# A change to a kernel

A Trainium2 kernel in Tile. Each change is traced through the code before it is run; then its result is given, and at the end why.

## The inputs

From the reference program:

~~~python
D_MODEL = 1024
BATCH = 1
SEQ = 1024
DEPTH = 1
DEC_BATCH = 8
DEC_SEQ = 1
PAST_LEN = 2048
PAGE_SIZE = 128
D_MIX = D_MODEL
M_WIDTH = D_MIX // 2
M_HEADS = 4
M_HD = M_WIDTH // M_HEADS
M_CHUNK = 128
A_WIDTH = D_MIX - M_WIDTH
A_HEADS = 8
A_HD = A_WIDTH // A_HEADS
A_KV = 2
A_GROUP = A_HEADS // A_KV
A_KVW = A_KV * A_HD
CMP_LEN = 32
CMP_STRIDE = 16
SLC_BLOCK = 64
N_SEL = 16
SLC_Q_BLK = 64
WINDOW = 512
Q_BLK = 128
N_BUCKETS = 32
MAX_DIST = 128
LN_EPS = 1e-5
ATT_SCALE = A_HD ** -0.5
DEEPNORM_ALPHA = (2.0 * DEPTH) ** 0.25
DEEPNORM_BETA = (8.0 * DEPTH) ** -0.25
IN_SPLITS = (M_WIDTH,) * 5 + (M_HEADS, M_HEADS) + (A_WIDTH,) + (A_KVW,) * 6 + (3 * A_HEADS, A_WIDTH)
D_IN = sum(IN_SPLITS)
F_GATE_OFF = 5 * M_WIDTH + M_HEADS
kernel_name = 'hymba_mlstm_nsa_deepnorm_step'
~~~

The reference program's inputs, by name, type and shape:

~~~text
x_prompt: float32 [1, 1024, 1024]
x_sample: float32 [8, 1, 1024]
cache_cmp_kv: float32 [1, 160, 128, 2, 2, 64]
cache_slc_kv: float32 [1, 160, 128, 2, 2, 64]
cache_win_kv: float32 [1, 8, 512, 2, 2, 64]
state_mlstm_C: float32 [1, 8, 4, 128, 128]
state_mlstm_n: float32 [1, 8, 4, 128]
state_mlstm_m: float32 [1, 8, 4]
page_table: int32 [8, 16]
c_prompt: float32 [1, 1024]
c_sample: float32 [8, 1024]
rel_bias: float32 [32, 8]
w_ada: float32 [1, 1024, 3072]
b_ada: float32 [1, 3072]
w_in: float32 [1, 1024, 4384]
b_in: float32 [1, 4384]
m_norm_g: float32 [1, 512]
cmp_pe: float32 [1, 2, 32, 64]
cmp_w1: float32 [1, 2, 32, 64, 64]
cmp_b1: float32 [1, 2, 64]
cmp_w2: float32 [1, 2, 64, 64]
w_out: float32 [1, 1024, 1024]
b_out: float32 [1, 1024]
ln_g: float32 [1, 1024]
ln_b: float32 [1, 1024]
~~~

## The kernel

This version passes the check below. Parts that the changes do not touch are left out, as marked.

~~~python
from contextlib import ExitStack
import numpy as np
import concourse.bass as bass
import concourse.bacc as bacc
import concourse.tile as tile
from concourse import mybir
F32 = mybir.dt.float32
F32R = mybir.dt.float32r
I32 = mybir.dt.int32
AF = mybir.ActivationFunctionType
ALU = mybir.AluOpType
AX = mybir.AxisListType
PSUM = bass.MemoryType.PSUM
DRAM = bass.MemoryType.DRAM
SEQ, D, DB = 1024, 1024, 8
NT = SEQ + DB
# ... lines 17 to 20 left out
COL = dict(qm=0, km=512, vm=1024, om=1536, zm=2048, im=2560, fm=2564, qa=2568, ck=3080, cv=3208,
# ... lines 22 to 32 left out
def shape_constants():
# ... lines 34 to 40 left out
    live = r < 16
# ... lines 42 to 49 left out
    mk = np.zeros((128, 2))
    mk[p[live], h[live] // 4] = 1.0
    a["mkv"] = mk
# ... lines 53 to 96 left out
class Plan:
# ... lines 98 to 179 left out
    def note(self, kind, op, a, kw):
# ... lines 181 to 186 left out
        for o in outs:
            ins.pop(next(i for i, x in enumerate(ins) if x is o))
# ... lines 189 to 236 left out
class Lanes:
    def __init__(self, plan):
        self.plan, self.lanes, self.flags = plan, [], set()
    def add(self, rank, gen, flag=None):
        self.lanes.append([rank, 0.0, None, gen, flag])
        self.lanes.sort(key=lambda l: l[0])
# ... lines 243 to 245 left out
    def run(self):
        p = self.plan
        while self.lanes:
            now = p.clock["PE"] + SLACK
            live = [l for l in self.lanes if l[2] is None or l[2] in self.flags]
# ... lines 251 to 255 left out
            except StopIteration:
                self.lanes.remove(best)
                if best[4]:
                    self.flags.add(best[4])
# ... lines 260 to 272 left out
def build(ctx, tc, I, O, dbg=None):
    nc = tc.nc
    plan = Plan()
    V, S, G = Engine(plan, "DVE", nc.vector), Engine(plan, "ACT", nc.scalar), Engine(plan, "POOL", nc.gpsimd)
    T, Q = Engine(plan, "PE", nc.tensor), Engine(plan, "DMA", nc.sync)
    lanes = Lanes(plan)
    flags = lanes.flags
    cp = ctx.enter_context(tc.tile_pool(name="cp", bufs=1))
    rp = ctx.enter_context(tc.tile_pool(name="rp", bufs=1))
    pp = ctx.enter_context(tc.tile_pool(name="pp", bufs=1, space=PSUM))
    dp = ctx.enter_context(tc.tile_pool(name="dp", bufs=1, space=DRAM))
    NR, NH = 40, 12
    ctx.enter_context(tc.manual_schedule())
    def R(shape, name, dt=F32):
        return rp.tile(shape, dt, name=name, tag="R", bufs=NR)
    def W(shape, name, tag, bufs, dt=F32):
        return rp.tile(shape, dt, name=name, tag=tag, bufs=bufs)
    def H(shape, name, dt=F32):
        return rp.tile(shape, dt, name=name, tag="H", bufs=NH)
    def C(shape, name, dt=F32):
        return cp.tile(shape, dt, name=name)
    owner, held = [None] * 8, [False] * 8
# ... lines 295 to 315 left out
    def dma(out, in_, eng=None):
        return (eng or Q).dma_start(out, in_)
# ... lines 318 to 320 left out
    def store(out, in_, flag=None):
        def later():
            yield [in_]
            dma(out, in_)
        lanes.add(-1, later(), flag)
# ... lines 326 to 342 left out
    dma(pti, bass.AP(tensor=pt.tensor, offset=pt.offset, ap=[[8, 16], [0, 8], [1, 8]]))
# ... lines 344 to 346 left out
    G.iota(io, pattern=[[0, 4]], base=0, channel_multiplier=1)
    V.tensor_scalar(io, io, 7, None, op0=ALU.bitwise_and)
# ... lines 349 to 356 left out
    def gather(pool, b, q, name):
        t = R([128, 4, 2, 2, 64], name)
        G.indirect_dma_start(out=t.rearrange("p r k c d -> p (r k c d)"), out_offset=None, in_=pool,
                             in_offset=bass.IndirectOffsetOnAxis(ap=idx[:, b, q:q + 1], axis=0))
        return t
    def rsqrt_steps(dst, var, n, eps, rows=slice(0, 128), eng=None):
        E = eng or V
        v = W([128, 4], "rs_v", "rs_v", 4)[rows, :n]
        y = W([128, 4], "rs_y", "rs_y", 4, I32)[rows, :n]
        t = W([128, 4], "rs_t", "rs_t", 4)[rows, :n]
# ... lines 367 to 389 left out
    def sooner(*engines):
        engines = [e if isinstance(e, tuple) else (e, 0.0) for e in engines]
        return min(engines, key=lambda e: plan.clock[e[0].kind] + e[1])[0]
    def copy(dst, src, *engines):
        e = sooner(*(engines or (S, V)))
# ... lines 395 to 398 left out
    def split(hi, lo, src, *engines):
        S.activation(hi, src, AF.Copy)
        sooner(*(engines or (G,))).tensor_tensor(lo, src, fb(hi), op=ALU.subtract)
    x_p = I["x_prompt"][0]
    xt, wada = {}, {}
    def x_load(b):
        x = xt[b] = R([128, 1024], "xt")
        dma(x, x_p[128 * b:128 * b + 128])
        flags.add("xt%d" % b)
    def ada_fetch(i):
        flags.add("wada%d" % i)
# ... lines 410 to 434 left out
    def w1_split():
        for c in range(2):
# ... lines 437 to 441 left out
            sooner((V, 1.2), (G, 2.3)).tensor_tensor(w1l[c], w1[c], fb(w1h[c]), op=ALU.subtract)
    cst = C([128, 1], "cst")
    def compress_const():
        yield [pe_raw]
        ps = yield from bank("tp")
# ... lines 447 to 451 left out
        ps = yield from bank("oo", True)
# ... lines 453 to 458 left out
        for c in range(2):
            r = slice(64 * c, 64 * c + 64)
            tmp = W([128, 1], "cst_t", "cst_t", 1)
# ... lines 462 to 469 left out
        V.tensor_scalar(u, u, 0.044715, 1.0, op0=ALU.mult, op1=ALU.add)
        V.tensor_tensor(u, u, x, op=ALU.mult)
        yield
        S.activation(u, u, AF.Tanh, scale=0.7978845608028654)
        V.scalar_tensor_tensor(dst, u, 1.0, x, op0=ALU.add, op1=ALU.mult)
# ... lines 475 to 479 left out
    def fetch(s):
        if s < 16 and s not in fetched:
            fetched.append(s)
            b0, q = 2 * (s // 4), s % 4
            raws[s] = [gather(cmp_pool, b0 + i, q, "pg") for i in range(2)]
    def compress():
        acc = [(yield from bank("sc", True)), (yield from bank("sc", True))]
        pgx = {}
        def permute():
            for s in range(16):
                if s > 1:
                    yield from done("pg%d" % (s - 2))
                pgx[s] = []
                for raw in raws.pop(s):
# ... lines 494 to 499 left out
                if s < AG or "h3" in flags:
                    fetch(s + 2)
                for _ in range(AP):
                    if stage:
                        stage.pop(0)()
                flags.add("pgx%d" % s)
# ... lines 506 to 517 left out
        def product(s, c, kv, hi, lo):
            for a in range(2):
                k = 2 * (s % 4) + a
                m = slice(a * 256, a * 256 + 256)
# ... lines 522 to 530 left out
        def step(s, c, kv, hi, lo):
# ... lines 532 to 534 left out
            if c and kv and s % 4 == 3:
# ... lines 536 to 538 left out
                for c in range(2):
                    r = slice(64 * c, 64 * c + 64)
# ... lines 541 to 549 left out
        for s in range(16):
            yield from done("pgx%d" % s)
            yield pgx[s]
            for c in range(2):
                for kv in range(2):
                    pend.append((yield from turn(s, c, kv)))
                    if len(pend) > 2:
                        yield from step(*pend.pop(0))
            pgx.pop(s)
            flags.add("pg%d" % s)
        while pend:
            yield from step(*pend.pop(0))
# ... lines 562 to 566 left out
        ps = yield from bank("oo")
        for kv in range(2):
# ... lines 569 to 571 left out
        ps = yield from bank("oo")
# ... lines 573 to 577 left out
    def halve(dst, src):
        if sooner(S, V) is S:
# ... lines 580 to 587 left out
        V.scalar_tensor_tensor(st9, st9, 1.0, craw, op0=ALU.add, op1=ALU.mult)
        V.memset(csT, 0.0)
        yield
        ps = yield from bank("oo")
# ... lines 592 to 596 left out
    mgd = dp.tile([128, 1024], F32, name="mgd")
    def ada(part):
# ... lines 599 to 628 left out
        if part == 2:
            store(mgd, modg.pop(part), "mgd")
# ... lines 631 to 635 left out
        ps = yield from bank("tp", True)
# ... lines 637 to 643 left out
    def ln_stats(x, mv, rows):
        st = W([128, 2, 6], "lnst", "lnst", 2)[rows]
# ... lines 646 to 651 left out
    def x_norm(q):
        hs = slice(2 * q, 2 * q + 2)
        for b in (2 * q, 2 * q + 1):
            yield from done("xt%d" % b)
            yield [xt[b]]
            ln_stats(xt[b], mvp[:, b, :], slice(0, 128))
# ... lines 658 to 663 left out
    def h_units(q):
        m = slice(256 * q, 256 * q + 256)
        for k in range(0, 8, 2):
# ... lines 667 to 675 left out
            for x in range(2):
                p, sc_, sh = ps[:, 256 * x:256 * x + 256], modT[:, 1, k + x, 8:9], modT[:, 0, k + x, 8:9]
                if sooner((V, 0.45), (S, 0.45)) is S:
# ... lines 679 to 683 left out
            if k == 6:
                flags.add("hk")
# ... lines 686 to 688 left out
            for x in range(2):
                sooner((V, 0.35), (G, 0.7)).tensor_tensor(hl[k + x][:, m], hf[:, x], fb(hh[k + x][:, m]), op=ALU.subtract)
            yield 0
    xs = R([8, 1024], "xs")
    def sample_h():
        mvs = C([8, 2], "mvs")
        ln_stats(xs, mvs, slice(0, 8))
        rss = C([8, 1], "rss")
        yield
        rsqrt(rss, mvs[:, 1:2], 1, 1e-5, slice(0, 8), eng=G)
# ... lines 699 to 701 left out
        ps = yield from bank("oo", True)
        for k in range(8):
            T.transpose(ps[:, 8 * k:8 * k + 8], xs[:, 128 * k:128 * k + 128], ident[0:8, 0:8])
        hs = H([128, 8, 8], "hs")
        yield
        V.tensor_tensor(hs, ps[:, 0:64].rearrange("p (k b) -> p k b", k=8), modT[:, 1, :, 0:8], op=ALU.mult)
        free(ps)
        V.tensor_tensor(hs, hs, modT[:, 0, :, 0:8], op=ALU.add)
        yield
        yield from done("hk")
        for k in range(8):
            S.activation(hh[k][:, SEQ:NT], hs[:, k], AF.Copy)
        yield
        for k in range(8):
            (G if k % 2 else V).tensor_tensor(hl[k][:, SEQ:NT], hs[:, k], fb(hh[k][:, SEQ:NT]), op=ALU.subtract)
    w_in = I["w_in"][0]
    TI = {"qm": 0, "km": 4, "vm": 8, "om": 12, "zm": 16, "qa": 20, "ck": 24, "cv": 25, "sk": 26, "sv": 27, "wk": 28,
# ... lines 719 to 727 stand in the diff
            return
        name, t = order[i]
        wf = wfs[i] = R([128, 8, 128], "wf")
        cols = [(COL["im"], 8), (COL["ga"], 24)] if name == "g" else [(COL[name] + 128 * t, 128)]
        used = 0
        for c0, n in cols:
            dma(wf[:, :, used:used + n], w_in[:, c0:c0 + n].rearrange("(k p) c -> p k c", p=128))
            used += n
    def w_split(i):
        if i >= len(order):
            return
        wf = wfs.pop(i)
        wh, wl = [R([128, 8, 128], x, F32R) for x in ("wh", "wl")]
        n = 32 if order[i][0] == "g" else 128
        split(wh[:, :, 0:n], wl[:, :, 0:n], wf[:, :, 0:n])
        if n == 32:
            V.tensor_copy(wh[:, :, 32:64], fb(wl)[:, :, 0:32])
# ... lines 745 to 752 left out
        ps = yield from bank("oo")
# ... lines 754 to 756 left out
    def done(*names):
        for n in names:
            if n not in flags:
                yield n
# ... lines 761 to 766 left out
    def begin():
# ... lines 768 to 778 left out
        for _ in range(AH):
            stage.pop(0)()
# ... lines 781 to 785 left out
        for q in range(4):
            yield from done("x%d" % q)
            yield from h_units(q)
            flags.add("h%d" % q)
# ... lines 790 to 799 left out
    def in_proj(i, evac, then=None):
# ... lines 801 to 806 left out
        wh, wl = whl.pop(i)
        w_fetch(i + 1)
        for x, (c0, w) in enumerate(CH):
# ... lines 810 to 812 left out
            m = slice(c0, c0 + w)
            for k in range(8):
                if order[i][0] == "g":
# ... lines 816 to 852 left out
        dma(rb31, bass.AP(tensor=rbias.tensor, offset=rbias.offset + 31 * 8, ap=[[0, 32], [1, 8]]))
# ... lines 854 to 863 left out
        ps = yield from bank("tp")
# ... lines 865 to 877 left out
    nmd = dp.tile([32, 128], F32, name="nmd")
# ... lines 879 to 883 left out
        V.scalar_tensor_tensor(dst, f, 0.0, u, op0=ALU.min, op1=ALU.subtract)
    def gates():
        ps = yield from bank("tp")
        for b in range(8):
            T.transpose(ps[:, 32 * b:32 * b + 32], GT[:, 128 * b:128 * b + 128], ident[0:32, 0:32])
        T.transpose(ps[0:8, 256:288], GT[:, SEQ:NT], ident[0:32, 0:32])
        gtok = ps[:, 0:256].rearrange("p (b c) -> p b c", b=8)
        S.activation(GB, gtok[:, :, 8:32], AF.Tanh, scale=0.5)
        V.tensor_scalar(GB, GB, 0.5, 0.5, op0=ALU.mult, op1=ALU.add)
# ... lines 893 to 901 left out
        ps = yield from bank("tp")
# ... lines 903 to 913 left out
        V.tensor_tensor(ga_, ig, cb, op=ALU.subtract)
        V.tensor_tensor_scan(gx, ga_, onz[:, 1], initial=-3.0e38, op0=ALU.max, op1=ALU.add)
        yield
        ps = yield from bank("tp")
# ... lines 918 to 927 left out
        store(O["m_p"].rearrange("l b h -> (l b) h"), MR[:, 8])
        ps = yield from bank("tp")
# ... lines 930 to 934 left out
        V.tensor_tensor(mt, NM, cb, op=ALU.subtract)
# ... lines 936 to 939 left out
        ps = yield from bank("tp")
# ... lines 941 to 947 left out
        ps = yield from bank("tp")
# ... lines 949 to 953 left out
        ps = yield from bank("tp")
        T.transpose(ps[:, 0:4], gr, ident[0:4, 0:4])
        V.tensor_scalar(g4, ps[:, 0:4], 0.25, None, op0=ALU.mult)
        yield
    g4 = C([128, 4], "g4")
    qtd = dp.tile([4, 128, SEQ], F32, name="qtd")
    qbd = C([128, 8, 32], "qbd")
    V.memset(qbd, 0.0)
    def q_done(t, q):
        yield [q]
        store(qtd[t], q[:, 0:SEQ], "qtd%d" % t)
        for h in (2 * t, 2 * t + 1):
            r = slice(64 * (h // 4), 64 * (h // 4) + 64)
            src = q[64 * (h % 2):64 * (h % 2) + 64, SEQ:NT].rearrange("p (j w) -> p j w", w=2)
# ... lines 968 to 974 left out
    kfd = dp.tile([2, 128, SEQ], F32, name="kfd")
    VT = {}
    vtd = dp.tile([2, 128, 8, 2, 64], F32, name="vtd")
    xtp = []
    outs_kv = {0: ("cmp_p", "cmp_s"), 1: ("slc_p", "slc_s"), 2: ("win_p", None)}
    def kv_done(br, s, f):
# ... lines 981 to 983 left out
        if br and s == 0:
            store(kfd[br - 1], f[:, 0:SEQ], "kfd%d" % br)
            V.tensor_copy(knew[:, br - 1], f[:, SEQ:NT])
        if br and s == 1:
            vt = R([128, 8, 2, 64], "vt")
        if br == 0:
            x = R([128, 8, 2, 64], "xtp")
            fv = f[:, 0:SEQ].rearrange("p (n a two) -> p two a n", a=8, two=2)
# ... lines 992 to 1009 left out
        if br and s == 1:
            store(vtd[br - 1], vt, "vtd%d" % br)
        ps = yield from bank("tp")
        T.transpose(ps[0:8, 0:128], f[:, SEQ:NT], ident)
        V.tensor_copy(skv[:, br, :, s, :], ps[0:8, 0:128].rearrange("p (k d) -> p k d", k=2))
        yield
        if s == 1:
            first = 1 if br == 2 else 0
            o = O[outs_kv[br][0]].rearrange("l b (a p) k c d -> (l b p) a (k c d)", p=128)
            for i in range(first, 2):
                store(o[:, 4 * (i - first):4 * (i - first) + 4], dst[i].rearrange("p a k c d -> p a (k c d)"))
            srow = skv[:, br].rearrange("p k c d -> p (k c d)")
            if br < 2:
                store(O[outs_kv[br][1]].rearrange("l b t k c d -> (l b t) (k c d)"), srow)
            else:
                store(O["win_s"][0, :, 511].rearrange("b k c d -> b (k c d)"), srow)
            kvt.pop(br)
# ... lines 1027 to 1029 left out
    def prompt_compress():
# ... lines 1031 to 1035 left out
        for c in range(2):
            r = slice(64 * c, 64 * c + 64)
# ... lines 1038 to 1048 left out
        ps = yield from bank("sc")
        for kv in range(2):
# ... lines 1051 to 1053 left out
        ps = yield from bank("sc")
        for kv in range(2):
# ... lines 1056 to 1076 left out
        ps = yield from bank("sc")
# ... lines 1078 to 1084 left out
        V.tensor_tensor_reduce(out=pc[:, 0:127], in0=ps[:, 0:127], in1=BC[:, 0:127], scale=NS, scalar=1.0e25,
                               op0=ALU.add, op1=ALU.min, accum_out=st[:, 0:1])
# ... lines 1087 to 1091 left out
        ps = yield from bank("tp")
# ... lines 1093 to 1099 left out
        ps = yield from bank("tp")
# ... lines 1101 to 1107 left out
        V.tensor_tensor(cmpt, oth, own, op=ALU.is_gt)
        V.tensor_tensor(eqt, oth, own, op=ALU.is_equal)
        V.tensor_tensor(eqt, eqt, kc("lower", 16).rearrange("p (a b) -> p a b", a=30), op=ALU.mult)
        V.tensor_tensor(cmpt, cmpt, eqt, op=ALU.add)
# ... lines 1112 to 1114 left out
        V.tensor_reduce(rank, cmpt, axis=AX.X, op=ALU.add)
        V.tensor_scalar(sl[:, 1:31], rank, 12.5, None, op0=ALU.is_lt)
        ps = yield from bank("sc")
# ... lines 1118 to 1149 left out
    def part_scores(part, x, ps):
        held_kts = []
        for j in (x, x + 2):
# ... lines 1153 to 1160 left out
            for i, kx in enumerate(kxs):
# ... lines 1162 to 1173 left out
    def part_values(part, ps):
# ... lines 1175 to 1194 left out
        po = yield from bank("sc", True)
        tiles = [parts.pop(4 * part + j) for j in range(4)]
        for w in range(2):
            for r in range(4):
                for j in range(4):
                    hr = slice(32 * j, 32 * j + 32)
                    T.matmul(po[hr, 128 * w:128 * w + 128], pT[:, r, hr], tiles[j][w][:, r, :, 1, :], start=(r == 0),
                             stop=(r == 3), skip_group_check=True)
            yield 0
        for j in range(4):
            flags.add("pu%d" % (4 * part + j))
        yield
        V.tensor_copy(PO[:, part] if part < 4 else POW, po[:, 0:256])
        free(po)
        yield
    def part_loads():
        yield from done("pcmp")
        for u in range(20):
# ... lines 1213 to 1215 left out
            flags.add("pf%d" % u)
# ... lines 1217 to 1228 left out
    def sample_merge():
        yield from done(*PARTS, "gates", *["kv%d" % i for i in range(6)])
        ps = yield from bank("sc")
# ... lines 1232 to 1239 left out
        ps = yield from bank("sc")
# ... lines 1241 to 1253 left out
        V.tensor_reduce(g3, gt, axis=AX.X, op=ALU.add)
# ... lines 1255 to 1261 left out
        V.tensor_reduce(mn, sl, axis=AX.X, op=ALU.min)
# ... lines 1263 to 1266 left out
        V.tensor_copy(sm[:, 0, 0:4], SMS[:, 0:4])
        V.tensor_copy(sm[:, 1, 0:1], SMS[:, 4:5])
        V.tensor_tensor(sm, sm, sl, op=ALU.mult)
        tt = C([128, 2], "tts")
        V.tensor_reduce(tt, sm, axis=AX.X, op=ALU.add)
        V.reciprocal(tt, tt)
        V.tensor_tensor(tt, tt, g3[:, 1:3], op=ALU.mult)
        V.tensor_tensor(sl, sl, tt[:, :, None].to_broadcast([128, 2, 5]), op=ALU.mult)
        acc = H([128, 256], "sacc")
        V.tensor_scalar(acc, PO[:, 0], sl[:, 0, 0:1], None, op0=ALU.mult)
        for i in range(1, 4):
            V.scalar_tensor_tensor(acc, PO[:, i], sl[:, 0, i:i + 1], acc, op0=ALU.mult, op1=ALU.add)
        V.scalar_tensor_tensor(acc, POW, sl[:, 1, 0:1], acc, op0=ALU.mult, op1=ALU.add)
        own_rows(OB[:, 1], acc.rearrange("p (a e) -> p a e", a=4))
        V.tensor_scalar(OS, OB[:, 0], g3[:, 0:1], None, op0=ALU.mult)
        V.tensor_tensor(OS, OS, OB[:, 1], op=ALU.add)
        for x in range(2):
            V.scalar_tensor_tensor(OS, vnr[:, x], sl[:, x, 4:5], OS, op0=ALU.mult, op1=ALU.add)
# ... lines 1285 to 1291 stand in the diff
            V.tensor_tensor(MXS[:, h], MXS[:, h], Gm[h], op=ALU.mult)
        ps = yield from bank("tp")
        T.transpose(ps[0:64, 0:128], OS, ident)
        p4 = ps[0:64, 0:128].rearrange("p (j w h) -> p j w h", j=4, w=4)
        for h in range(8):
            r = slice(64 * (h % 2), 64 * (h % 2) + 64)
            z = SZS[r, h // 2, :].rearrange("p (j w) -> p j w", w=2)
            o = MXS[r, 4 + h // 2, :].rearrange("p (j w) -> p j w", w=2)
            V.scalar_tensor_tensor(o, p4[:, :, 0:2, h], 0.5, z, op0=ALU.mult, op1=ALU.mult)
        yield
    QS3 = C([128, 3, 4, 8], "QS3")
    NPT = C([128, 4], "NPT")
    Gm = [C([128, 8], "gsm%d" % h) for h in range(4)]
    mxd = dp.tile([8, 128, SEQ], F32, name="mxd")
    def mlstm_v(h, vf, vx):
        yield [vf]
        V.tensor_copy(QS3[:, 2, h, :], vf[:, SEQ:NT])
        V.memset(vx[:, :, 128:129], 1.0)
        for g in range(2):
            ps = yield from bank("tp")
            for c in range(4):
                b = slice(128 * (4 * g + c), 128 * (4 * g + c) + 128)
# ... lines 1314 to 1316 left out
    def mlstm_decay(h, g, d):
# ... lines 1318 to 1320 left out
        dma(wt, bass.AP(tensor=a.tensor, offset=a.offset + g * 2048 + h * 128, ap=[[0, 128], [512, 4], [1, 128]]))
        yield [wt]
        G.tensor_tensor(wt, wt, ka("tril")[:, None, :].to_broadcast([128, 4, 128]), op=ALU.add)
# ... lines 1324 to 1326 left out
    def mlstm_prep(h, g, q, k, d):
# ... lines 1328 to 1330 left out
        ps = yield from bank("tp")
        for c in range(4):
            b = slice(128 * (4 * g + c), 128 * (4 * g + c) + 128)
# ... lines 1334 to 1338 left out
        ps = yield from bank("sc")
        for c in range(4):
            b = slice(128 * (4 * g + c), 128 * (4 * g + c) + 128)
            T.matmul(ps[:, 128 * c:128 * c + 128], k[:, b], q[:, b], start=True, stop=True)
        w4 = wt.rearrange("p c t -> p (c t)")
        V.tensor_tensor(w4, ps, w4, op=ALU.mult)
        yield
    def mlstm_norm(h, g, q, nd):
        E = V if h == 3 and g else G
        r0 = 16 * g + h
        den = W([128, 4], "den", "den", 2)
        dn = nd[:, :, 128]
        V.scalar_tensor_tensor(den, dn, -1.0, dn, op0=ALU.mult, op1=ALU.max)
        V.tensor_tensor(den, den, PKT[:, 2, r0:r0 + 13:4], op=ALU.max)
        V.reciprocal(den, den)
        st = W([128, 4, 6], "mst", "mst", 2)
        mv = W([128, 4, 2], "mmv", "mmv", 2)
        for c in range(4):
            V.bn_stats(st[:, c], nd[:, c, 0:128])
            V.bn_aggr(mv[:, c], st[:, c])
        va = W([128, 4], "mva", "mva", 2)
        V.tensor_tensor(va, mv[:, :, 1], den, op=ALU.mult)
        V.tensor_tensor(va, va, den, op=ALU.mult)
        yield
        rsqrt(va, va, 4, 1e-5, eng=E)
        yield
        V.tensor_tensor(va, va, den, op=ALU.mult)
# ... lines 1366 to 1376 stand in the diff
            V.tensor_copy(QS3[:, x, h, :], t[:, SEQ:NT])
        if h == 3:
            flags.add("qs3")
        yield from done("gates", "scmp", "mv%d" % h)
        cx = None
        lanes.add(MR, mlstm_prep(h, 0, q, k, d), "mp%d0" % h)
        for g in range(2):
            yield from done("mp%d%d" % (h, g))
            wt, kw = d["wt", g], d["kw", g]
            nd = W([128, 4, 129], "nd", "nd", 2)
            for c in range(4):
                cc = 4 * g + c
                r = 4 * cc + h
                b = slice(128 * cc, 128 * cc + 128)
                ps = yield from bank("sc", True)
                T.matmul(ps[:, 0:129], kw[:, c], vx[:, cc], start=True, stop=True)
                if cc:
                    T.matmul(ps[:, 256:385], q[:, b], cx[:, 0:129], start=True, stop=True)
                cn = W([128, 132], "cx", "cx", 3)
# ... lines 1396 to 1416 left out
        store(O["C_p"][0, 0, h], cx[:, 0:128])
        S.activation(NPT[:, h:h + 1], cx[:, 128:129], AF.Copy)
        if h == 3:
# ... lines 1420 to 1424 left out
            store(O["n_p"].rearrange("l b h d -> (l b h) d"), npo)
        yield from done("mn%d0" % h, "mn%d1" % h)
        store(mxd[h], q[:, 0:SEQ], "mxd%d" % h)
        flags.add("next%d" % h)
    MR = 2
    MP = 3
    def sample_mlstm():
# ... lines 1432 to 1441 left out
        V.tensor_tensor(lfs, lfs, m_in, op=ALU.add)
# ... lines 1443 to 1445 left out
        store(O["m_s"].rearrange("l b h -> (l b) h"), mtn)
# ... lines 1447 to 1461 left out
        ps = yield from bank("tp")
# ... lines 1463 to 1469 left out
        ps = yield from bank("tp")
# ... lines 1471 to 1492 left out
        for h in range(4):
            store(O["n_s"][0, :, h], nn[32 * h:32 * h + 8])
# ... lines 1495 to 1501 left out
        for i, t in enumerate((kwr, TR[:, 2])):
# ... lines 1503 to 1517 left out
        for h in range(4):
            t = Ct[h]
            yield [t, qm8, num]
            r = slice(32 * h, 32 * h + 32)
# ... lines 1522 to 1526 left out
            for g in range(2):
                ps = yield from bank("sc")
                b4 = slice(4 * g, 4 * g + 4)
# ... lines 1530 to 1533 left out
            store(O["C_s"][0, :, h].rearrange("b d e -> d b e"), t)
# ... lines 1535 to 1544 left out
        ps = yield from bank("tp")
        T.transpose(ps[:, 0:128], num, ident)
        for h in range(4):
            V.tensor_scalar(MXS[:, h], ps[:, 32 * h:32 * h + 8], g4[:, h:h + 1], None, op0=ALU.mult)
    NB, KS_, KW, QS = {}, {}, {}, {}
    CBT, KC = [], []
    ur = dp.tile([8, 128, 384], F32, name="ur")
    def bias_tables():
# ... lines 1553 to 1555 left out
        ps = yield from bank("tp")
# ... lines 1557 to 1564 left out
        ud = dp.tile([8, 384], F32, name="ud")
        dma(ud, ut)
        dma(ur, ud[:, None, :].to_broadcast([8, 128, 384]))
        ps = yield from bank("tp", True)
# ... lines 1569 to 1593 left out
    def key_stacks(kv):
        r = slice(64 * kv, 64 * kv + 64)
        KS_[kv], KW[kv] = R([128, NT], "kst", F32R), R([128, SEQ], "kst", F32R)
        if not KC:
            KC.append(H([128, 2, SEQ + 64 - NT], "kcs", F32R))
# ... lines 1599 to 1601 left out
        for t in range(2):
            m = slice(512 * t, 512 * t + 512)
            for i, k in enumerate((KS_[kv], KW[kv])):
# ... lines 1605 to 1619 left out
            flags.add("ks%d%d" % (kv, t))
    def query_stack(kv, qb):
        hi, lo = H([128, 4, 128], "qs", F32R), H([128, 4, 128], "ql", F32R)
        QS[kv, qb] = hi, lo
        src = H([128, 4, 128], "qf")
        for hf in range(2):
            dma(src[64 * hf:64 * hf + 64].rearrange("p (a b) t -> p a b t", a=2),
                qtd[2 * kv:2 * kv + 2, :, 128 * qb:128 * qb + 128].rearrange("a (b p) t -> p a b t", b=2))
# ... lines 1628 to 1630 left out
        V.tensor_tensor(lo, src, fb(hi), op=ALU.subtract)
        yield
    mk = {}
    def projections():
# ... lines 1635 to 1641 left out
        for i, (name, t) in enumerate(order):
# ... lines 1643 to 1648 left out
                    V.tensor_tensor(GT[:, c0:c0 + n], ps[0:32], low, op=ALU.add)
                yield from in_proj(i, evg)
                lanes.add(2, gates(), "gates")
            elif name == "qa":
                q = R([128, NT], "qt")
                yield from in_proj(i, plain(q, b))
                lanes.add(2, q_done(t, q), "q%d" % t)
                if t == 0:
                    lanes.add(4, ada(2))
            elif name == "za":
                z = R([128, NT], "sz")
                def evz2(ps, c0, n, z=z, b=b, bh=bh):
                    m = slice(c0, c0 + n)
                    tz = H([128, 344], "tz")
                    S.activation(tz, ps, AF.Tanh, bias=bh, scale=0.5)
                    S.activation(z[:, m], ps, AF.Identity, bias=b)
                    yield [z[:, m]]
# ... lines 1666 to 1672 stand in the diff
                yield from in_proj(i, plain(f, b))
                br, s = "csw".index(name[0]), "kv".index(name[1])
                lanes.add(2, kv_done(br, s, f), "kv%d" % (2 * br + s))
                if name == "cv":
                    lanes.add(2, prompt_compress(), "pcmp")
            elif name == "vm":
                if t == 0:
                    yield from done(*PARTS)
                d = R([128, NT], "vm")
                yield from in_proj(i, plain(d, b))
                mk["vx"] = R([128, 8, 129], "vx")
                lanes.add(2, mlstm_v(t, d, mk["vx"]), "mv%d" % t)
            elif name == "qm":
                if t:
                    yield from done("next%d" % (t - 1))
                if t > 1:
                    yield from done("m%d" % (t - 2))
                d = mk["qm"] = R([128, NT], "qm")
                yield from in_proj(i, plain(d, b))
            elif name == "km":
                mk["d"] = {}
                lanes.add(MR, mlstm_decay(t, 0, mk["d"]), "md%d0" % t)
                d = R([128, NT], "km")
                def evk(ps, c0, n, d=d, b=b):
                    V.tensor_scalar(d[:, c0:c0 + n], ps, b, 128.0 ** -0.5, op0=ALU.add, op1=ALU.mult)
                yield from in_proj(i, evk)
                lanes.add(2, mlstm_head(t, mk.pop("qm"), d, mk.pop("vx"), mk["d"]), "m%d" % t)
            elif name == "om":
# ... lines 1701 to 1707 stand in the diff
                    S.activation(tz, ps, AF.Tanh, bias=bh, scale=0.5)
                    S.activation(zv, ps, AF.Identity, bias=b)
                    yield [zv]
                    V.scalar_tensor_tensor(tz, tz, 1.0, zv, op0=ALU.add, op1=ALU.mult)
                    m = slice(c0, c0 + n)
# ... lines 1713 to 1720 stand in the diff
    def attention():
        yield from done("sbias")
        lanes.add(4, bias_tables(), "bt")
        yield from done("kv5", "pcmp", "gates", "vtd1", "vtd2", "kfd1", "kfd2", "qtd0", "qtd1", "qtd2", "qtd3", "bt")
        lanes.add(2, key_stacks(0), "ks0")
        lanes.add(2, query_stack(0, 0), "qs00")
        lanes.add(0, all_scores(), "scores")
        lanes.add(0, win_shift())
        lanes.add(1, all_values(), "values")
        lanes.add(9, output(), "out")
    def score_chunks(nb):
        tot = 64 + 128 * nb
        if tot <= 512:
            return [(0, tot)]
        if tot <= 768:
            return [(0, tot - 256), (tot - 256, tot)]
        if tot <= 960:
# ... lines 1738 to 1745 left out
    class Unit:
        def __init__(self, kv, qb, pair):
            self.kv, self.qb, self.pair, self.nb = kv, qb, pair, qb + 1
# ... lines 1749 to 1752 left out
        def scores(self):
            kv, qb, nb, nbw, ca, cw = self.kv, self.qb, self.nb, self.nbw, self.ca, self.cw
# ... lines 1755 to 1758 left out
            self.nbs = nbs = W([128, 2, 3, 3], "nbs", "nbs", 4)
            self.sm = sm = W([128, 2, 3, 3], "sm", "sm", 4)
            G.memset(nbs, 3.0e38)
            G.memset(sm, 0.0)
            for g in range(2):
                h = 4 * kv + 2 * self.pair + g
# ... lines 1765 to 1767 left out
                else:
                    pa, pw = R([128, SEQ], "pa"), R([128, 704], "pw")
                self.PA.append(pa)
                self.PW.append(pw)
                qh, ql = (q[:, 2 * self.pair + g] for q in QS[kv, qb])
# ... lines 1773 to 1775 left out
                for i, (c0, c1) in enumerate(ca):
# ... lines 1777 to 1783 left out
                    if i == 0:
                        o = pw[:, oc:oc + 64]
                        reduce_part(o, ps[:, 0:64], CBT[0][:, h, 56 - 8 * qb:120 - 8 * qb], None, nbs[:, g, 0, 0:1])
# ... lines 1787 to 1794 left out
                    if c1 > near0:
                        b0 = 256 - (c1 - near0)
                        e0 = max(s0, near0)
                        reduce_part(pa[:, e0 - 64:c1 - 64], ps[:, e0 - c0:n], NB[kv][:, 2 * self.pair + g, b0:256], init,
# ... lines 1799 to 1802 left out
                for i, (c0, c1) in enumerate(cw):
# ... lines 1804 to 1817 left out
                    if c1 > nearw:
                        b0 = 256 - (c1 - nearw)
                        e0 = max(s0, nearw)
                        reduce_part(pw[:, e0:c1], ps[:, e0 - c0:n], NB[kv][:, 2 * self.pair + g, b0:256], init, acc)
# ... lines 1822 to 1824 left out
        def factors(self):
            nbs, sm = self.nbs, self.sm
            h0 = 4 * self.kv + 2 * self.pair
            mn = W([128, 2, 3], "mn", "mn", 4)
            tot = W([128, 2, 3], "tot", "tot", 4)
            self.ef = ef = W([128, 2, 3, 3], "ef", "ef", 4)
            V.tensor_reduce(mn, nbs, axis=AX.X, op=ALU.min)
            yield
            V.tensor_tensor(ef, mn[:, :, :, None].to_broadcast([128, 2, 3, 3]), nbs, op=ALU.subtract)
            yield
            S.activation(ef, ef, AF.Exp)
            yield
            V.tensor_tensor(sm, sm, ef, op=ALU.mult)
            yield
            V.tensor_reduce(tot, sm, axis=AX.X, op=ALU.add)
            yield
            V.tensor_scalar(tot, tot, 1.0e-30, None, op0=ALU.max)
            yield
            V.reciprocal(tot, tot)
            yield
            V.tensor_tensor(tot, tot, GB[:, self.qb].rearrange("p (b h) -> p h b", b=3)[:, h0:h0 + 2], op=ALU.mult)
            V.tensor_tensor(ef, ef, tot[:, :, :, None].to_broadcast([128, 2, 3, 3]), op=ALU.mult)
# ... lines 1847 to 1852 stand in the diff
            chunks += [(self.PW, c0, c1, 2, x) for x, (c0, c1) in enumerate(cw)]
            blocks = [(self.PW, oc - 64, 128, vcp[:, kv], 0)]
            for k, (P, c0, c1, br, x) in enumerate(chunks[1:], 1):
                for o in range(c0, c1, 128):
                    i = o // 128 + (nb - nbw if br == 2 else 0)
                    blocks.append((P, o, 128, VT[kv][:, br - 1, i], k))
            groups = [blocks[i:i + 2] for i in range(0, len(blocks), 2)]
            scaled = [0]
            def scale(upto):
                while scaled[0] < min(upto, len(chunks)):
                    P, c0, c1, br, x = chunks[scaled[0]]
                    scaled[0] += 1
                    n = c1 - c0
                    for g in range(2):
                        a, f = P[g][:, c0:c1], self.ef[:, g, br, x:x + 1]
                        e = sooner((S, 0.06 + n / 1140.0), (V, 0.066 + n / 1900.0))
                        if e is S:
                            S.activation(a, a, AF.Copy, scale=f)
                        else:
                            e.tensor_scalar(a, a, f, None, op0=ALU.mult)
            po = yield from bank("oo", True)
            n = sum(len(g) for g in groups)
            count, pend = [0], []
            def product(pt, group):
                for b, (P, o, k, v, _) in enumerate(group):
                    for x in range(2):
                        T.matmul(po[64 * x:64 * x + 64, 0:128], v, pt[0:k, 256 * b + 128 * x:256 * b + 128 * x + 128],
                                 start=(count[0] == 0), stop=(count[0] == n - 1))
                    count[0] += 1
            scale(2)
            for group in groups:
                scale(group[-1][4] + 2)
                k = group[0][2]
                yield [P[g][:, o:o + k] for P, o, k, v, _ in group for g in range(2)]
                ps = yield from bank("tp")
                for b, (P, o, _, v, _) in enumerate(group):
                    for g in range(2):
                        T.transpose(ps[0:k, 256 * b + 128 * g:256 * b + 128 * g + 128], P[g][:, o:o + k], ident)
                pt = H([128, 512], "pt")
                copy(pt[0:k, 0:256 * len(group)], ps[0:k, 0:256 * len(group)])
                pend.append((pt, group))
                if len(pend) > LAG + 1:
                    yield [pend[1][0]]
                    product(*pend.pop(0))
                    product(*pend.pop(0))
# ... lines 1898 to 1908 stand in the diff
    LAG = 2
    def all_scores():
        first = 0
        for u, unit in enumerate(units):
            kv, qb = unit.kv, unit.qb
            yield from done(*["ks%d%d" % (kv, t) for t in range(qb // 4 + 1)], "qs%d%d" % (kv, qb))
            while True:
                used = sum(2 if x.nb <= 3 else 4 for x in units[first:u + 1])
                limit = BUDGET if "smlstm" in flags else 8 if set(PARTS) <= flags else PB - 2 * len(parts)
                if u - first < 4 and used <= limit:
                    break
                if first < u:
                    yield from done("v%d" % first)
                    first += 1
                else:
                    yield from done("pu%d" % min(parts, default=0))
            if unit.pair == 0:
                nx = units[min(u + 2, 31)]
                if nx.qb != qb or nx.kv != kv:
                    lanes.add(1, query_stack(nx.kv, nx.qb), "qs%d%d" % (nx.kv, nx.qb))
            yield from unit.scores()
            lanes.add(0, unit.factors(), "s%d" % u)
            if unit.pair:
                QS.pop((kv, qb))
# ... lines 1933 to 1936 left out
    def all_values():
        for u, unit in enumerate(units):
            yield from done("s%d" % u)
            yield from unit.values()
            flags.add("v%d" % u)
        flags.update("next%d" % h for h in range(4))
# ... lines 1943 to 1946 left out
    def finish(r, rows, dst, last=None):
        mv = W([128, 2], "fmv", "fmv", 3)[rows]
        rs = W([128, 1], "frs", "frs", 3)[rows]
        nm = W([128, 1], "fnm", "fnm", 3)[rows]
# ... lines 1951 to 1960 left out
        a, b = slice(0, n), slice(n, 1024)
        S.activation(r[:, a], r[:, a], AF.Identity, bias=nm, scale=rs)
        (sooner((V, 1.2), (G, 3.5)) if last is None else G).tensor_tensor(r[:, a], r[:, a], og["lg"][rows, a], op=ALU.mult)
        G.tensor_tensor(r[:, a], r[:, a], og["lb"][rows, a], op=ALU.add)
# ... lines 1965 to 1971 left out
    gpd = dp.tile([1, 1024], F32, name="gpd")
# ... lines 1973 to 1976 left out
    def out_gate():
# ... lines 1978 to 1984 left out
        for x in range(2):
            m = slice(512 * x, 512 * x + 512)
# ... lines 1987 to 1990 left out
        store(gpd, smp[8:9], "gpd")
# ... lines 1992 to 1995 left out
        G.tensor_tensor(bo, bo, gate, op=ALU.mult)
    def out_weights(ks, *after):
# ... lines 1998 to 2003 left out
        for k, w in zip(ks, wof):
            yield [w, og["gate"]]
            sooner((V, 1.2), (G, 2.3)).tensor_tensor(w, w, og["gate"], op=ALU.mult)
# ... lines 2007 to 2010 left out
            sooner((V, 1.2), (G, 2.3)).tensor_tensor(wol[k], w, fb(woh[k]), op=ALU.subtract)
    def out_samples():
# ... lines 2013 to 2017 left out
        for k0 in (0, 4):
# ... lines 2019 to 2023 left out
            for x in range(2):
                m = slice(512 * x, 512 * x + 512)
# ... lines 2026 to 2029 left out
        for x in range(2):
            m = slice(512 * x, 512 * x + 512)
# ... lines 2032 to 2035 left out
            yield
        V.tensor_tensor(ys, ys, gsb, op=ALU.mult)
        V.scalar_tensor_tensor(ys, xs2, ALPHA, ys, op0=ALU.mult, op1=ALU.add)
        yield from finish(ys, slice(32, 40), O["y_sample"].rearrange("b t d -> (b t) d"))
    def output():
        lanes.add(4, out_gate(), "gate")
        lanes.add(6, out_weights((4,), "values"), "w4")
        lanes.add(6, out_weights((5,), "values"), "w5")
        lanes.add(6, out_weights((6,), "smlstm"), "w6")
        lanes.add(6, out_weights((7,), "w6"), "w7")
        lanes.add(6, out_weights((0,), "smlstm", "zm2"), "w0")
        lanes.add(6, out_weights((1,), "w0", "proj"), "w1")
        lanes.add(3.5, out_weights((2, 3), "proj"), "w2")
        lanes.add(7, out_samples())
        mix, po = {}, {}
        PIECES = [((0, 512), None), ((512, 1024), None)], [((0, 512), "sc"), ((512, 768), "mm"), ((768, 1024), "sc")]
        last_st = W([128, 4, 6], "last_st", "last_st", 1)
        def ln_part(x, st, m):
# ... lines 2054 to 2066 stand in the diff
            split(*mix[t, i], p, (V, 0.6), (G, 1.2))
            yield
        def res_load(t):
            xr = mix[t] = R([128, 1024], "xr")
            dma(xr, x_p[128 * t:128 * t + 128])
            yield [xr]
            V.scalar_tensor_tensor(xr, xr, ALPHA, og["bo"], op0=ALU.mult, op1=ALU.add)
        def load(t):
            if t < 8:
                lanes.add(4, mix_load(t, 1), "mixb%d" % t)
                lanes.add(4, mix_load(t, 0), "mixa%d" % t)
                lanes.add(4, res_load(t), "res%d" % t)
        yield from done("gate", *["z%d" % t for t in range(4)])
        lanes.add(4, mix_load(0, 1), "mixb0")
        lanes.add(4, mix_load(1, 1), "mixb1")
        lanes.add(4, mix_load(2, 1), "mixb2")
        def first_loads():
            yield from done("proj", "w7", *["%s%d" % (n, t) for n in ("mxd", "o") for t in range(4)])
# ... lines 2085 to 2096 left out
        for t, i in [(t, i) for i in (1, 0) for t in range(3)] + [(t, i) for t in range(3, 8) for i in (1, 0)]:
# ... lines 2098 to 2100 left out
            yield from done("w%d" % (2 + 5 * i), "mix%s%d" % ("ab"[i], t))
            hi, lo = mix.pop((t, i))
            for x, (m, tag) in enumerate(PIECES[t == 7]):
                m, n = slice(*m), m[1] - m[0]
                if i:
                    po[t, x] = (yield from bank(tag or (["sc", "mm"][t % 2] if t != 2 else ["sc", "oo"][x]), True))[:, 0:n]
                ps = po[t, x]
# ... lines 2108 to 2114 left out
                if i == 0:
                    yield from done("res%d" % t)
                    xr = mix[t]
# ... lines 2118 to 2122 left out
            if i == 0:
                flags.add("out%d" % t)
                lanes.add(1, finish(xr, slice(0, 128), O["y_prompt"][0, 128 * t:128 * t + 128],
# ... lines 2126 to 2135 left out
    arrays, I, O, dbg = {}, {}, {}, {}
# ... lines 2137 to 2140 left out
        I[name] = nc.dram_tensor("in_" + name, a.shape, mybir.dt.from_np(a.dtype), kind="ExternalInput").ap()
# ... lines 2142 to 2153 left out
~~~

## The check

Each version is built for the chip and then run in the instruction-level simulator with its race detector on. The run must end, and the outputs must be finite and agree with the reference within bounds. A version can fail by a data race, a semaphore race, a deadlock, NaN or inf, wrong values, a read of memory that it has not written, or a refusal by the build. The simulator fills memory that was never written with NaN and refuses most reads of bytes that still belong to an earlier tile. Tile gives a tile its slot at its first write; tiles of one tag take their slots in the order in which the code first writes them, while other ready work may be reordered; a deadlock over slots is found when the kernel is built.

## Change 1, to the kernel above

~~~diff
--- before.py
+++ after.py
@@ -719,9 +719,9 @@
           "wv": 29, "za": 30}
     order = [("qa", t) for t in range(4)] + [("g", 0)]
     order += [(n, 0) for n in ("ck", "cv", "sk", "sv", "wk", "wv")] + [("za", t) for t in range(4)]
-    five, three, two = ("vm", "qm", "km", "om", "zm"), ("vm", "qm", "km"), ("om", "zm")
+    five = ("vm", "qm", "km", "om", "zm")
     order += [(n, 0) for n in five]
-    order += [(n, 1) for n in five] + [(n, h) for h in (2, 3) for n in three] + [(n, h) for h in (2, 3) for n in two]
+    order += [(n, h) for h in (1, 2, 3) for n in five]
     wfs, whl = {}, {}
     def w_fetch(i):
         if i >= len(order):
@@ -1285,7 +1285,7 @@
         yield
     MXS = C([128, 8, 8], "MXS")
     SZS = C([128, 4, 8], "SZS")
-    gtd = dp.tile([8, 128, SEQ], F32, name="gtd")
+    gtd = dp.tile([4, 128, SEQ], F32, name="gtd")
     def sample_mix():
         yield from done("merge", "smlstm", "o0", "o1", "o2", "o3", "z0", "z1", "z2", "z3")
         for h in range(4):
@@ -1366,11 +1366,13 @@
         for c in range(4):
             V.tensor_scalar(nd[:, c, 0:128], nd[:, c, 0:128], mv[:, c, 0:1], va[:, c:c + 1], op0=ALU.subtract,
                             op1=ALU.mult)
-        yield
+        yield from done("zm%d" % h)
+        yield [mk["to", h]]
         ps = yield from bank("tp")
         for c in range(4):
             T.transpose(ps[:, 128 * c:128 * c + 128], nd[:, c, 0:128], ident)
-        V.tensor_scalar(q[:, 512 * g:512 * g + 512], ps, g4[:, h:h + 1], None, op0=ALU.mult)
+        m = slice(512 * g, 512 * g + 512)
+        V.scalar_tensor_tensor(q[:, m], ps, g4[:, h:h + 1], mk["to", h][:, m], op0=ALU.mult, op1=ALU.mult)
         yield
     def mlstm_head(h, q, k, vx, d):
         for x, t in enumerate((q, k)):
@@ -1666,7 +1668,7 @@
                     V.scalar_tensor_tensor(z[:, m], tz, 1.0, z[:, m], op0=ALU.add, op1=ALU.mult)
                 def z_done(t=t, z=z):
                     V.tensor_copy(SZS[:, t], z[:, SEQ:NT])
-                    store(gtd[4 + t], z[:, 0:SEQ], "z%d" % t)
+                    store(gtd[t], z[:, 0:SEQ], "z%d" % t)
                 yield from in_proj(i, evz2, z_done)
             elif name in ("ck", "cv", "sk", "sv", "wk", "wv"):
                 f = R([128, NT], "kvf")
@@ -1701,7 +1703,7 @@
                 to = mk["om"] = R([128, NT], "to")
                 yield from in_proj(i, act_tanh(to, bh))
             else:
-                to = mk.pop("om")
+                to = mk["to", t] = mk.pop("om")
                 def evz(ps, c0, n, to=to, b=b, bh=bh):
                     tz = H([128, 344], "tz")
                     zv = H([128, 344], "zv")
@@ -1713,8 +1715,8 @@
                     V.scalar_tensor_tensor(to[:, m], to[:, m], 1.0, tz, op0=ALU.add, op1=ALU.mult)
                 def o_done(t=t, to=to):
                     V.tensor_copy(Gm[t], to[:, SEQ:NT])
-                    store(gtd[t], to[:, 0:SEQ], "o%d" % t)
                     flags.add("zm%d" % t)
+                    flags.add("o%d" % t)
                 yield from in_proj(i, evz, o_done)
         hh.clear()
         hl.clear()
@@ -1847,6 +1849,9 @@
             yield
         def values(self):
             kv, nb, nbw, ca, cw = self.kv, self.nb, self.nbw, self.ca, self.cw
+            yield from done("z%d" % (2 * kv + self.pair))
+            ao = W([128, 128], "ao", "ao", 2)
+            dma(ao, gtd[2 * kv + self.pair, :, 128 * self.qb:128 * self.qb + 128])
             oc = 128 * nbw
             chunks = [(self.PW, oc, oc + 64, 0, 0)]
             chunks += [(self.PA, max(c0 - 64, 0), c1 - 64, 1, x) for x, (c0, c1) in enumerate(ca)]
@@ -1898,11 +1903,10 @@
             yield [x[0] for x in pend]
             while pend:
                 product(*pend.pop(0))
-            yield [po]
-            o = W([128, 128], "ao", "ao", 2)
-            V.tensor_scalar(o, po[:, 0:128], 0.5, None, op0=ALU.mult)
+            yield [po, ao]
+            V.scalar_tensor_tensor(ao, po[:, 0:128], 0.5, ao, op0=ALU.mult, op1=ALU.mult)
             free(po)
-            store(mxd[4 + 2 * kv + self.pair, :, 128 * self.qb:128 * self.qb + 128], o,
+            store(mxd[4 + 2 * kv + self.pair, :, 128 * self.qb:128 * self.qb + 128], ao,
                   "mxa%d" % units.index(self))
             self.PA, self.PW = [], []
     units = [Unit(kv, qb if kv == 0 else 7 - qb, pair) for kv in range(2) for qb in range(8) for pair in range(2)]
@@ -2054,13 +2058,9 @@
             for c in range(m.start, m.stop, 256):
                 V.bn_stats(st[:, c // 256, :], x[:, c:c + 256])
         def mix_load(t, i):
-            pg = R([128, 2, 4, 128], "mix")
-            for j, d in enumerate((mxd, gtd)):
-                dma(pg[:, j], d[4 * i:4 * i + 4, :, 128 * t:128 * t + 128].rearrange("h p t -> p h t"))
-            yield [pg]
-            p = pg[:, 0]
-            sooner((V, 0.6), (G, 1.2)).tensor_tensor(p, p, pg[:, 1], op=ALU.mult)
-            yield
+            p = R([128, 4, 128], "mix")
+            dma(p, mxd[4 * i:4 * i + 4, :, 128 * t:128 * t + 128].rearrange("h p t -> p h t"))
+            yield [p]
             if t > 2:
                 yield from done("out%d" % (t - 2))
             mix[t, i] = (H([128, 4, 128], "mixh", F32R), H([128, 4, 128], "mixl", F32R))
~~~

### Trace

1. The diff, hunk by hunk.
 - `order`: heads 2 and 3 now go `vm qm km om zm` each, instead of three, three, two, two.
 - `gtd`: the DRAM tile shrinks from 8 to 4 planes.
 - `mlstm_norm`: waits for `zm%d` and for the tile `mk["to", h]`; the last write of `q` becomes a three-operand product.
 - `z_done`: stores to `gtd[t]` instead of `gtd[4 + t]`.
 - `zm` branch: records `mk["to", t]`. `o_done` drops its store and sets `o%d` directly.
 - `Unit.values`: waits for `z`, loads the gate into `ao` (tag "ao", 2 slots), multiplies in place and stores `ao`.
 - `mix_load`: one load of `mxd` into `[128, 4, 128]`, without the product.

2. Order list. The list has 4 qa, 1 g, 6 kv and 4 za, then 5 x 4 = 20 entries. Before it was 15 + 5 + 5 + 6 + 4 = 35, and it is still 35. `three` and `two` have no other printed user. Each `km` still follows its own `qm` and `vm`, so `mk.pop("qm")` and `mk.pop("vx")` find their keys. `mk["om"]` is written by `om` t and popped by `zm` t directly after. With order (om2, zm2, vm3, ...) the key is never overwritten while in use.

3. Can the new wait close a cycle? `mlstm_norm(h, g)` now stops at `done("zm%d" % h)`. The flag comes from `o_done`, which the `projections` lane hands to `in_proj` at entry `zm` h. That lane stops at `yield from done("next%d" % (t - 1))` for `qm` t, and `next` h needs `mn%d0` and `mn%d1`.
 - h = 0: the lane passes vm0, qm0 (t = 0, no wait), km0, om0, zm0, and `zm0` can be set. Both norms can go on, `next0` follows, and qm1 is released.
 - h = 2: qm2 waits on `next1` and `m0`; zm1 came earlier. km2, om2 and zm2 have no printed wait on a later head, so `zm2` precedes vm3 and qm3.
 - h = 3: zm3 is the last entry, and nothing before it waits for `next3`.
 Under the old list the norm of head 2 would have waited for zm2, placed after qm3, which waits for `next2`: a cycle. The reordering removes exactly that. No cycle between lanes.

4. What does a norm lane hold while it waits? The new wait stands before `ps = yield from bank("tp")`, so no PSUM bank is held. It holds `nd` with 2 slots: g = 0 and g = 1 of one head take both. Head h + 1 writes its first `nd` only after km(h+1), which follows qm(h+1) and so normally `next` h. `all_values` also sets all `next` flags at its end, but zm h precedes qm h + 1 in the list anyway, so the norm lane is likely already runnable. The small tiles `va`, `mv`, `den` are read before the wait.

5. The new product in `mlstm_norm`. `V.scalar_tensor_tensor(q[:, m], ps, g4[:, h:h + 1], mk["to", h][:, m], ...)` has one tensor input in PSUM, one in SBUF, and a `[128, 1]` scalar. The Trainium skill's PSUM page allows VectorE at most one tensor input from PSUM, and pointer scalars do not count. Shapes: ps is 128 x 512; m is 0:512 for g = 0 and 512:1024 for g = 1; `to` is `[128, NT]` with NT = 1032. Both slices fit.
 Who writes `to`? `act_tanh(to, bh)` in om and `V.scalar_tensor_tensor(to[:, m], to[:, m], 1.0, tz, ...)` in zm, before `o_done`. The list `[mk["to", h]]` is evaluated after `done`, so the key exists. All those writes are traced before the read, and Tile orders them.

6. Are values kept? Before, plane h of `mxd` held norm x g4 and plane h of `gtd` held `to`; their product entered the output. Now `mxd[h]` stores the product. The samples take `Gm[t]`, copied from `to[:, SEQ:NT]`, and `MXS[:, h]` from `num` with `g4`; `q[:, SEQ:NT]` is untouched by m. Is q overwritten early? g = 0 writes columns 0:512, whose reads in prep 0 and in the head's first four chunks precede the norm's `nd`. The g = 1 half lies elsewhere. No double gating on the mLSTM side.

7. The attention gate. The old pair was `mxd[4 + t]` times `gtd[4 + t]`. The new read is `gtd[2 * kv + self.pair, :, 128 * qb : +128]`, and the result goes to `mxd[4 + 2 * kv + self.pair]`. First unit: kv 0, qb 0, pair 0 reads plane 0, columns 0:128. A middle one, kv 1 with reversed qb 7 and pair 0, reads plane 2, columns 896:1024. The last, kv 1, qb 0, pair 1, reads plane 3, columns 0:128. Planes 0 to 3 exist. Partition and token layout equal those of the later `mix_load` product. The factor 0.5 stays.

8. Is the gate written before that read? `store(gtd[t], z[:, 0:SEQ], "z%d" % t)` gives its lane that flag, and `Lanes.run` adds it at StopIteration, after `dma` is issued. `values` waits for `z%d` first, so the write is traced before the read. The Trainium skill's DMA page says two DMAs on one queue are not ordered without a completion wait; Tile supplies that wait for a dependency on a traced DRAM tile. Closed.

9. The "ao" slots. Unit u's store is queued in a rank -1 lane; unit u + 2's first write of `ao` is now a DMA at its start, on the same sync queue. Could that load come first and wait on a store behind it? The whole of unit u + 1 lies between, with its bank, transposes and `yield [po, ao]`, while the store lane needs only the product of unit u and has the lowest rank number. The pick rule at lines 251 to 255 is left out, so this is likely rather than proved. Two slots hold u + 1 and u + 2.
 The product `(ao, po, 0.5, ao)` has one PSUM input and updates in place element for element. `Plan.note` drops one occurrence of each output, leaving `ao` as an input too.

10. The tail. `mix_load` reads only `mxd` into 4 x 128 columns and passes `p` to `split` with the tile shape of `mixh`. Its wait on earlier writes of `mxd` is not inside it; the old body read `mxd` at the same point, and the gating lines of `out_gate` and `first_loads` are partly left out. For the i = 0 planes, `first_loads` still waits for `mxd0` to `mxd3`. `o%d` comes earlier now, but no DRAM plane depends on it any more. `sample_mix` needs `Gm` only, copied before the flag.

11. Slots of tag "R", 40. Slot size does not grow: "vx" and `[128, NT]` both take 4128 bytes. Lifetime does: `to` h lasted until its store and now lasts until norm (h, 1). Near vm(h+1) it stands beside q, k and vx of head h and vm, vx of head h + 1, so one tile more there. It ends before `next` h, hence normally before qm(h+1) is written. For heads 2 and 3, the old list held `to` beside head 3's q, k and vx as well.
 `out_weights((0,), "smlstm", "zm2")` loses some delay, since zm2 is now before `qs3`; it rests on "smlstm" instead. om3 and zm3 still remain, as they did after the old zm2. The full count of live R tiles needs left-out lines (`hh`, `BUDGET`, `PB`), so the total cannot be formed. A slot deadlock at the build remains possible, not shown.

12. Weighing. The lane order, gate planes, operands and product values all close. The riskiest new access is the gate read in `mlstm_norm`; it is closed by `yield from done("zm%d" % h)` together with the new `order` line, which puts zm h before qm h + 1. The open points are the longer life of `to` in the 40 R slots and the "ao" queue order. If there is a failure, a slot deadlock at the build is the likeliest; the printed lines favour a pass.

Verdict before the run: it passes the check (chance of passing: 71 in 100).

### Result

The version passed the check.

## Why change 1 passed

A near version deadlocked:

~~~text
DeadlockException: Deadlock detected!
Tile nd_10829 (needed by I-10836, InstTensorCopy from kernel.py::235) is waiting for a slot of tag 'nd' (without tag= or offset=, a tile's tag is its name) of pool 'rp' (bufs=2); all of that tag's slots are held by nd_10241, nd_10460.
If the tiles on a line above must be live at the same time, raise bufs= for their tag or give some of them another tag.
  line 2151, in kernel: nc, arrays = program(inputs)
  line 2146, in program: with tile.TileContext(nc) as tc, ExitStack() as ctx:
~~~

From that version to this one:

~~~diff
--- before.py
+++ after.py
@@ -720,7 +720,7 @@
     order = [("qa", t) for t in range(4)] + [("g", 0)]
     order += [(n, 0) for n in ("ck", "cv", "sk", "sv", "wk", "wv")] + [("za", t) for t in range(4)]
-    five, three, two = ("vm", "qm", "km", "om", "zm"), ("vm", "qm", "km"), ("om", "zm")
+    five = ("vm", "qm", "km", "om", "zm")
     order += [(n, 0) for n in five]
-    order += [(n, 1) for n in five] + [(n, h) for h in (2, 3) for n in three] + [(n, h) for h in (2, 3) for n in two]
+    order += [(n, h) for h in (1, 2, 3) for n in five]
     wfs, whl = {}, {}
     def w_fetch(i):
~~~

The easiest break was `nd`, a tag with two slots. Each head writes two `nd` tiles, and each `mlstm_norm` lane now stops at `yield from done("zm%d" % h)` before the transposes that read its tile. `order += [(n, h) for h in (1, 2, 3) for n in five]` keeps this right: `zm` of head h is projected before `qm` of head h + 1, so the norms can finish and `mlstm_head` can set `next%d` before the next head normally starts.

The near version differs only in the order. There `zm` 2 comes after `qm` 3, which waits for `next2`, which needs head 2's norms, which need `zm2`. That wait is not endless: `all_values` ends with `flags.update("next%d" % h for h in range(4))`. Then `qm` 3 goes on and head 3 can write a third `nd` while head 2's two tiles still await reads. The message agrees: `nd_10829` waits, and `nd_10241` and `nd_10460` hold all `bufs=2`. It does not name heads; heads 2 and 3 are likely.

The rule comes from the message and the check's text: a tile takes its slot at its first write, and a slot cycle is found at the build. The near version's order gives no program, so nothing of it reaches a chip. The passing version's chip run is not run.

The trace in hindsight. The forecast was right. Step 3 decided it with the new `order`, and step 4 counted the two `nd` slots a head takes. Step 3 is false where the old list is called "which waits for `next2`: a cycle" as if final: `all_values` sets every `next` flag at its end, which step 4 itself quotes, and the run stopped on `nd` slots instead. The result settles step 11's doubt about the 40 R slots and step 9's about the "ao" order, for the build and simulator only. Step 9 leaned on the left-out pick rule, step 10 on left-out parts of `out_gate` and `first_loads`, and step 11 on left-out live tiles.

To carry over. When a consumer lane gets a new wait on a later-produced flag, check that its producer precedes whatever starts the next user of the two-slot tile the waiting lane holds, including any code that sets the guarding flag early.
